# A change to a kernel

A Trainium2 kernel in raw Bass. Each change is traced through the code before it is run; then its result is given, and at the end why.

## The inputs

From the reference program:

~~~python
D_MODEL = 1024
BATCH = 1
SEQ = 2048
DEPTH = 1
HEAD_DIM = 64
A_HEADS = 8
B_HEADS = 8
B_KV_HEADS = 2
IDX_HEADS = 4
IDX_DIM = 64
TOPK_MAX = 256
WINDOW = 128
BLOCK = 128
N_BUCKETS = 32
MAX_DISTANCE = 128
D_FF = 3072
CONV_W = 3
LN_EPS = 1e-5
ALPHA = (2 * DEPTH) ** 0.25
BETA = (8 * DEPTH) ** -0.25
A_Q = A_HEADS * HEAD_DIM
A_KV = HEAD_DIM
IDX_Q = IDX_HEADS * IDX_DIM
IDX_K = IDX_DIM
IDX_W = IDX_HEADS
B_Q = B_HEADS * HEAD_DIM
B_KV = B_KV_HEADS * HEAD_DIM
GATE = 2 * D_MODEL
IN_SIZES = (A_Q, A_KV, A_KV, IDX_Q, IDX_K, IDX_W, B_Q, B_KV, B_KV, GATE)
IN_VALUE_SLOTS = (2, 8)
D_IN = sum(IN_SIZES)
SPLIT_POINTS = tuple(int(c) for c in np.cumsum(IN_SIZES)[:-1])
kernel_name = "hybrid_dsa_swa_sink_gated_deepnorm"
_drawn_inputs = setup_inputs
def setup_inputs(seed: int = 0) -> dict:
    key = jax.random.key(seed)
    ks = jax.random.split(key, 16)
    f32 = jnp.float32
    nrm = lambda k, shape, s: jax.random.normal(k, shape, f32) * s
    col_scale = jnp.concatenate([
        jnp.full((n,), BETA if idx in IN_VALUE_SLOTS else 1.0, f32)
        for idx, n in enumerate(IN_SIZES)])
    return {
        "x": nrm(ks[0], (BATCH, SEQ, D_MODEL), 1.0),
        "w_in": nrm(ks[1], (DEPTH, D_MODEL, D_IN), D_MODEL ** -0.5) * col_scale,
        "w_pa": nrm(ks[2], (DEPTH, A_Q, D_MODEL), A_Q ** -0.5 * BETA),
        "w_pb": nrm(ks[3], (DEPTH, B_Q, D_MODEL), B_Q ** -0.5 * BETA),
        "w_o": nrm(ks[4], (DEPTH, D_MODEL, D_MODEL), D_MODEL ** -0.5 * BETA),
        "attn_sinks": nrm(ks[5], (DEPTH, B_HEADS), 0.5),
        "rel_bias": nrm(ks[6], (N_BUCKETS, A_HEADS + B_HEADS), 0.5),
        "ln1_g": 1.0 + nrm(ks[7], (DEPTH, D_MODEL), 0.02),
        "ln1_b": nrm(ks[8], (DEPTH, D_MODEL), 0.02),
        "w_up": nrm(ks[9], (DEPTH, D_MODEL, 2 * D_FF), D_MODEL ** -0.5 * BETA),
        "conv_w": nrm(ks[10], (DEPTH, CONV_W, 2 * D_FF), CONV_W ** -0.5),
        "conv_b": nrm(ks[11], (DEPTH, 2 * D_FF), 0.02),
        "w_down": nrm(ks[12], (DEPTH, D_FF, D_MODEL), D_FF ** -0.5 * BETA),
        "ln2_g": 1.0 + nrm(ks[13], (DEPTH, D_MODEL), 0.02),
        "ln2_b": nrm(ks[14], (DEPTH, D_MODEL), 0.02),
    }
def setup_inputs(seed=0):
    import zlib
    import numpy as np
    out = dict(_drawn_inputs(seed))
    spreads = {}
    factors = {'w_pa': 4.281,
     'w_pb': 3.557,
     'w_o': 2.741,
     'attn_sinks': 29.528,
     'rel_bias': 7.048,
     'ln1_g': 7.754,
     'ln1_b': 8.184,
     'conv_b': 8.0,
     'ln2_g': 7.512,
     'ln2_b': 7.876}
    for name, (base, spread) in spreads.items():
        noise = np.random.default_rng([zlib.crc32(name.encode()), seed]).standard_normal(out[name].shape)
        drawn = base * np.exp(spread * noise) if base else spread * noise
        out[name] = __import__('jax').numpy.asarray(drawn.astype(out[name].dtype))
    for name, factor in factors.items():
        out[name] = (out[name] * factor).astype(out[name].dtype)
    return out
~~~

## The kernel

This version passes the check below. Parts that the changes do not touch are left out, as marked.

~~~python
from contextlib import ExitStack
import concourse.bass as bass
from concourse import mybir
ALU = mybir.AluOpType
ACT = mybir.ActivationFunctionType
AX = mybir.AxisListType
F32 = mybir.dt.float32
F32R = mybir.dt.float32r
BF16 = mybir.dt.bfloat16
I32 = mybir.dt.int32
P = 128
SEQ, DM, DH = 2048, 1024, 64
NB = SEQ // P
KT = DM // P
# ... lines 15 to 23 left out
C_QA, C_KA, C_QI, C_KI, C_WI, C_QB, C_KB, C_VB, C_G = 0, 512, 640, 896, 960, 964, 1476, 1604, 1732
# ... lines 25 to 27 left out
CH = 512
NCH = SEQ // CH
BAND = 384
class Stage:
# ... lines 32 to 36 left out
    def __exit__(self, *a):
        done = self.ctx.__exit__(*a)
        self.nc.clear_and_free_semaphores(self.sems)
        self.nc.all_engine_barrier()
        return done
    def sb(self, name, shape, dt):
        return self.ctx.enter_context(self.nc.sbuf_tensor(f"{self.name}_{name}", shape, dt))
    def ps(self, name, shape, dt=F32):
        return self.ctx.enter_context(self.nc.psum_tensor(f"{self.name}_{name}", shape, dt))
# ... lines 46 to 50 left out
def f32(ap):
    return ap.bitcast(F32)
def split3(pe, out, ahi, alo, bhi, blo, first, last):
    pe.matmul(out, ahi, bhi, start=first, stop=False)
    pe.matmul(out, ahi, blo, start=False, stop=False)
    return pe.matmul(out, alo, bhi, start=False, stop=last)
def stage_front(nc, xt, w_idx, w_main, rel, onehot, zt, mask, bands, ident, sca, khh, near, nearq, kva):
    with Stage(nc, "frt") as s:
# ... lines 59 to 61 left out
        M, NA = len(blocks), 5
# ... lines 63 to 66 left out
        NT, RW, RO = len(tiles), 3, 4
        xh = s.sb("xh", [P, 2, KT, CH], F32R)
        early = ExitStack()
        def first(name, shape, dt):
            return early.enter_context(nc.sbuf_tensor(f"frt_{name}", shape, dt))
        xr = first("xr", [P, 2, KT, CH], F32)
# ... lines 73 to 75 left out
        wr = first("wr", [P, RW, KT, P], F32)
        early.close()
        wl = s.sb("wl", [P, RW, KT, P], F32R)
# ... lines 79 to 84 left out
        ir = first("ir", [P, KT, WI], F32)
        early.close()
        il = first("il", [P, KT, WI], F32R)
        ih = first("ih", [P, KT, WI], F32R)
        oh = first("oh", [P, 2, BAND], F32)
        row = first("row", [16, 2, BAND], F32)
        val = first("val", [P, 16], F32)
        wt = first("wt", [IDX_HEADS, CH], F32)
        early.close()
        scb = s.sb("scb", [P, off[M] - off[HALF]], F32)
        qst = first("qst", [P, 2, IDX_HEADS, CH], F32R)
        klo = first("klo", [P, SEQ], F32R)
        rl = first("rl", [P, IDX_HEADS, CH], F32)
# ... lines 98 to 101 left out
        acc = s.ps("acc", [P, 4, CH])
# ... lines 103 to 106 left out
        S = {n: s.sem(n) for n in names}
# ... lines 108 to 123 left out
        plan = [("x", 0, 0), ("iw", 0, 0), ("x", 0, 1), ("iw", 1, 0), ("x", 1, 0), ("x", 1, 1)]
# ... lines 125 to 129 left out
        plan += columns(0) + moves(0) + [("tab", 0, 0), ("x", 2, 0), ("x", 2, 1)] + columns(1) + moves(1)
        plan += [("w", 0, 0), ("wt", 0, 0), ("x", 3, 0), ("x", 3, 1)]
        fill = columns(2)
        plan += fill[:2] + [("score", 0, 0)] + fill[2:4] + [("score", 1, 0)] + fill[4:6] + [("wt", 1, 0), ("w", 1, 0)] + fill[6:] + moves(2)
        fill = columns(3)
        for g in range(upto[0], upto[1]):
            plan += [("score", g, 0)] + fill[:3]
            fill = fill[3:]
            if g == upto[0] + 1:
                plan += [("wt", 2, 0), ("w", 2, 0)]
        plan += moves(3)
# ... lines 141 to 160 left out
        for j in range(NM):
            at.append((ends[j] + 4.0, ("evict", j, 0)))
# ... lines 163 to 181 left out
        plan += [op for t, op in sorted(at, key=lambda z: z[0])]
# ... lines 183 to 188 left out
        def _(sp):
            def load_x(i, h):
                a = i % 2
                if i == 2 or i == 3:
                    sp.wait_ge(S["cm"], 3 * (i - 1))
                elif i >= 4:
                    sp.wait_ge(S["mm"], x_free[i] + 1)
                sp.dma_start(xr[:, a, 4 * h:4 * h + 4, :], xt[x_chunk[i], :, 4 * h:4 * h + 4, :]).then_inc(lx[a][h], 16)
            def load_iw(h):
                sp.dma_start(ir[:, 4 * h:4 * h + 4, :], w_idx[:, 4 * h:4 * h + 4, :]).then_inc(S[f"iw{h}"], 16)
            def load_w(l):
                if l >= RW:
                    sp.wait_ge(S["mm"], final[l - RW] + 1)
                sp.dma_start(wr[:, l % RW], w_main[l % NT]).then_inc(S[f"lw{l % RW}"], 16)
            def store(j):
                l, a = items[j]
                r0, c0 = tiles[l % NT], x_chunk[x_load[j]] * CH
                sp.wait_ge(S["ev"], j + 1)
                sp.dma_start(zt[r0:r0 + P, c0:c0 + CH], out[:, j % RO, :]).then_inc(S[f"st{j % RO}"], 16)
            def fetch():
                sp.wait_ge(S["dd"], IDX_HEADS * len(work))
                for j in range(NM):
                    if tiles[items[j][0] % NT] == C_KA:
                        sp.wait_ge(S[f"st{j % RO}"], 16 * (j // RO + 1))
# ... lines 213 to 223 left out
            load_x(0, 0)
            load_iw(0)
            load_x(0, 1)
            load_iw(1)
            load_x(1, 0)
            load_x(1, 1)
# ... lines 230 to 235 left out
            for i in (2, 3):
                load_x(i, 0)
                load_x(i, 1)
# ... lines 239 to 242 left out
            for op, j, k in plan:
                if op == "lw":
                    load_w(j)
                elif op == "lx":
                    load_x(j, k)
# ... lines 248 to 253 left out
            for r in range(RO):
                sp.wait_ge(S[f"st{r}"], 16 * (NM // RO))
            sp.wait_ge(S["pre"], 16 * 7)
        @block.gpsimd
        def _(pool):
# ... lines 259 to 268 left out
            for op, j, k in plan:
                if op == "w":
                    pool.wait_ge(S["whd"], j + 1)
                    pool.tensor_tensor(wl[:, j % RW], wr[:, j % RW], f32(wh[:, j % RW]), ALU.subtract).then_inc(S["wld"], 1)
# ... lines 273 to 287 left out
        def _(act):
            counts = 0
            for op, j, k in plan:
                if op == "x":
                    a, kk = j % 2, slice(4 * k, 4 * k + 4)
                    act.wait_ge(lx[a][k], 16 * (j // 2 + 1))
                    act.activation(xh[:, a, kk, :], xr[:, a, kk, :], ACT.Copy).then_inc(S["xhd" if j < 4 else "xhp"], 1)
                elif op == "iw":
                    act.wait_ge(S[f"iw{j}"], 16)
                    act.activation(ih[:, 4 * j:4 * j + 4, :], ir[:, 4 * j:4 * j + 4, :], ACT.Copy).then_inc(S["iwh"], 1)
                elif op == "w":
                    act.wait_ge(S[f"lw{j % RW}"], 16 * (j // RW + 1))
                    act.activation(wh[:, j % RW], wr[:, j % RW], ACT.Copy).then_inc(S["whd"], 1)
                elif op == "move":
                    t, cs = k, slice(j * CH, (j + 1) * CH)
                    act.wait_ge(S["cm"], 3 * j + t + 1)
                    if t < 2:
                        if j >= 2:
                            act.wait_ge(S["dm"], IDX_HEADS * upto[j - 2])
                        act.activation(qst[0:DH, j % 2, 2 * t, :], acc[0:DH, t, :], ACT.Copy)
                        act.activation(qst[0:DH, j % 2, 2 * t + 1, :], acc[DH:P, t, :], ACT.Copy)
                        act.activation(qst[DH:P, j % 2, 2 * t + 1, :], acc[DH:P, t, :], ACT.Copy).then_inc(S["iev"], 1)
                    else:
                        if j:
                            act.wait_ge(S["tr"], j)
                        act.activation(wt[:], acc[DH:DH + IDX_HEADS, t, :], ACT.Copy)
                        act.activation(khh[0:DH, cs], acc[0:DH, t, :], ACT.Copy)
                        act.activation(khh[DH:P, cs], acc[0:DH, t, :], ACT.Copy).then_inc(S["iev"], 1)
# ... lines 316 to 322 left out
                elif op == "evict":
                    act.wait_ge(S["mm"], j + 1)
                    if j >= RO:
                        act.wait_ge(S[f"st{j % RO}"], 16 * (j // RO))
                    act.activation(out[:, j % RO, :], acc[:, j % 4, :], ACT.Copy).then_inc(S["ev"], 1)
                elif op == "count":
# ... lines 329 to 332 left out
                    act.activation(junk[:, counts % 2, 0:w], scores(k), ACT.Sign, scale=-1.0, bias=cand[:, k:k + 1].bitcast(F32),
# ... lines 334 to 336 left out
        def _(dve):
# ... lines 338 to 347 left out
            def low_columns(c, t):
                dve.wait_ge(S["iev"], 3 * c + t + 1)
                if t < 2:
                    even, odd = qst[:, c % 2, 2 * t, :], qst[:, c % 2, 2 * t + 1, :]
                    dve.tensor_tensor(even[DH:P], acc[0:DH, t, :], f32(even[0:DH]), ALU.subtract)
                    dve.tensor_tensor(odd[DH:P], acc[DH:P, t, :], f32(odd[DH:P]), ALU.subtract).then_inc(S["iq"], 1)
                else:
                    cs = slice(c * CH, (c + 1) * CH)
                    dve.wait_ge(S["kz"], 1)
                    dve.tensor_tensor(klo[0:DH, cs], acc[0:DH, t, :], f32(khh[0:DH, cs]), ALU.subtract).then_inc(S["iq"], 1)
# ... lines 358 to 434 left out
            for op, j, k in plan:
# ... lines 436 to 446 left out
                elif op == "wt":
                    dve.wait_ge(S["tr"], j + 1)
                    dve.tensor_scalar(wi[:, 4 * j:4 * j + 4, :], acc[:, 3, 0:4 * IDX_HEADS].rearrange("p (n h) -> p n h", n=4),
# ... lines 450 to 461 left out
        def _(pe):
            def column(c, t, k):
# ... lines 464 to 469 left out
                ins = split3(pe, acc[0:w, t, :], ih[:, k, f0:f0 + w], il[:, k, f0:f0 + w], xh[:, c % 2, k, :], xl[:, c % 2, k, :],
# ... lines 471 to 485 left out
            def main(j, k):
# ... lines 487 to 500 left out
                ins = split3(pe, acc[:, j % 4, :], wh[:, r, k, :], wl[:, r, k, :], xh[:, a % 2, k, :], xl[:, a % 2, k, :],
# ... lines 502 to 504 left out
            for op, j, k in plan:
# ... lines 506 to 512 left out
                elif op == "wt":
# ... lines 514 to 516 left out
                    for n in range(4):
                        ins = pe.transpose(acc[:, 3, n * IDX_HEADS:(n + 1) * IDX_HEADS], wt[:, n * P:(n + 1) * P],
# ... lines 519 to 524 left out
ORDER = "0 w 1 w 2 w 3 w 4 w 5 w 6 w 7 w 8 w 9 w 10 w 11 w 12 w 13 14 w 15 w w"
def stage_rest(nc, zt, mask, sinks, yt, ident, near, nearq, kva, pf, plo, phi, dg, y, den, M,
               x_in, w_pa, w_pb, w_o, ln1_g, ln1_b, x1, w_up, conv_w, conv_b, w_down, ln2_g, ln2_b, out):
    with Stage(nc, "rs") as s:
        NQ, PS, LAG = 4, 4, 3
        local = iter(range(NB))
        seq = [(1, next(local)) if o == "w" else (0, int(o)) for o in ORDER.split()]
        index = {b: i for i, b in enumerate(seq)}
        pairs = [2 if kind else n + 1 for kind, n in seq]
        first = [sum(pairs[:b]) for b in range(len(seq) + 1)]
        steps = [(b, i) for b in range(len(seq)) for i in range(pairs[b])]
# ... lines 536 to 544 left out
        names = ("lsn", "rnd", "kr", "kdone", "tp", "tpe", "vdone", "bhd", "bld", "c0", "c1", "c2", "cst",
                 "lq0", "lq1", "lm0", "lm1", "lm2", "lb0", "lb1", "qr", "qd", "kh", "kd", "vt", "vh", "vd", "sqd", "sqr", "dvl",
                 "dgd", "nm", "q2d", "std", "ex", "ph", "pl", "pv", "eva", "evd", "rc", "yd", "st0", "st1")
        S = {n: s.sem(f"a_{n}") for n in names}
        NQ, TQ, TB, R = 4, CH, 4, 3
        NU = NQ * KT
        NH, TH = 4, CH
        NS = FT
        G, RH = 3, 6
        NG = NS // G
        NK = NH * NS
        NP = 2 * NH * NG
        stat1, stat2, mv1, mv2, rstd1, rstd2, mhalf = (M[n] for n in ("stat1", "stat2", "mv1", "mv2", "rstd1", "rstd2", "mhalf"))
        woh, wor, wol, mh, mf, ml, xr, gb1, yh, yr, yl = (M[n] for n in ("woh", "wor", "wol", "mh", "mf", "ml", "xr", "gb1", "yh", "yr", "yl"))
        ph, pr, pl, sg = ([M[f"{n}{i}"] for i in range(R)] for n in ("ph", "pr", "pl", "sg"))
        acc, ur, uh, ul = ([M[f"{n}{i}"] for i in range(2)] for n in ("acc", "ur", "uh", "ul"))
        xh, xl, hh, hl, dr, dh, dl, c = (M[n] for n in ("xh", "xl", "hh", "hl", "dr", "dh", "dl", "c"))
        gb2, cw, cb, halo = (M[n] for n in ("gb2", "cw", "cb", "halo"))
        names = ("wr", "ws", "yld0", "yld1", "yr", "ys", "pr", "ps", "sgd", "ab", "md", "mr", "mu", "mo", "rd1", "dvl", "gb1",
                 "mhd", "ms1", "pw1", "od1", "gd",
                 "tr", "xhd", "xld", "cl", "gb2", "ul0", "ul1", "uhd", "uld", "dl0", "dl1", "dhd", "dsd", "um", "cs", "cv",
                 "ge", "hm", "hr", "hs", "dm", "da", "ms2", "pw2", "od2", "so0", "so1")
        T = {n: s.sem(n) for n in names}
        wl = [s.sem(f"wl{m}") for m in range(KT)]
        pld, gl = ([s.sem(f"{n}{i}") for i in range(R)] for n in ("pld", "gl"))
# ... lines 570 to 575 stand in the diff
        for q in range(NH):
            for t in range(NS):
                ffn_plan.append(("up", q, t))
                if t >= G and t % G < 2:
                    ffn_plan.append(("down", q, (t // G - 1, t % G, range(TB))))
            if q + 1 < NH:
                ffn_plan += [("turn", q + 1, g) for g in (0, 1)] + [("late", q, (NG - 1, 0, range(TB)))]
                ffn_plan += [("turn", q + 1, g) for g in (2, 3, 4, 5)] + [("down", q, (NG - 1, 1, range(2)))]
                ffn_plan += [("turn", q + 1, g) for g in (6, 7)] + [("down", q, (NG - 1, 1, range(2, TB)))]
        block = s.block()
        widest = index[0, NB - 1]
        last_block = len(seq) - 1
        done_by = max(index[kind, n] for kind in range(2) for n in range(TQ // P))
        def tops_of(b):
            kind, n = seq[b]
            if kind:
                return [(h, 0) for h in range(0, HEADS, 2)]
            return [(h, c) for h in range(HEADS) for c in range(-(-(n + 1) * P // CH))]
        plan, later, pend = [], [], []
        for b, (kind, n) in enumerate(seq):
# ... lines 596 to 599 left out
        def is_ready(op, b):
            n = seq[b][1]
            if op == "q":
                return b == len(asked) and (not asked or tick > asked[b - 1])
            if op == "kv":
                return n < 2 or nv >= first[index[1, n - 2] + 1]
# ... lines 606 to 612 left out
        while nv < len(steps):
            room, left = [], 2.2
            cur = steps[nl][0] if nl < len(steps) else len(seq)
            for b in range(min(len(seq), cur + NQ)):
                while pend[b] and left > 0.3 and is_ready(pend[b][0][0], b):
                    op, _, x = pend[b].pop(0)
                    if op == "q" or op == "kv":
                        asked[b] = tick
                        plan.append((op, b, x))
# ... lines 622 to 625 left out
                    elif op == "spread":
                        spread_at[b] = tick
                        left -= 0.5
                    elif op == "vt":
                        left = 0.0
                    else:
                        left -= 0.2 + (0.5 if seq[b][0] else min(CH, (seq[b][1] + 1) * P - x[1] * CH) / 1024.0)
            can = nl < len(steps) and not pend[steps[nl][0]] and spread_at[steps[nl][0]] + 1 < tick
            if can:
                plan.append(("logits", *steps[nl]))
                nl += 1
            plan += room[:1]
            if nv < (nl - LAG if can else nl):
                b, i = steps[nv]
                plan.append(("values", b, (i, 0)))
                plan += room[1:2]
                plan.append(("values", b, (i, 1)))
                plan += room[2:]
# ... lines 644 to 650 stand in the diff
            later = later[2:]
            tick += 1
        plan += later
        users, where = [], {}
        for op, b, x in plan:
            if op in ("top", "spread", "vt"):
                where[(op, b, x)] = len(users)
                users.append((op, b, x))
        tops = [u for u in users if u[0] == "top"]
        top_no = {u: i for i, u in enumerate(tops)}
        top_end = [1 + max(top_no[("top", b, x)] for x in tops_of(b)) for b in range(len(seq))]
        q_order = [b for op, b, x in plan if op == "q"]
        assert q_order == list(range(len(seq)))
        @block.sync
        def _(sp):
            def load_queries(b):
                kind, n = seq[b]
                c0 = C_QB if kind else C_QA
                if b >= 2:
                    sp.wait_ge(S["qd"], b - 1)
                for half in range(2):
                    sp.dma_start(kr[half * DH:(half + 1) * DH, b % 2, :].rearrange("p (h q) -> p h q", h=HEADS),
                                 zt[c0:c0 + HEADS * DH, n * P:(n + 1) * P].rearrange("(h d) q -> d h q", d=DH)
                                 ).then_inc(S[f"lq{b % 2}"], 16)
                if not kind and n >= 2:
                    if n >= 5:
                        sp.wait_ge(S["std"], first[index[0, n - 3] + 1])
# ... lines 678 to 688 left out
            def load_unit(u):
                q, m = u // KT, u % KT
                if u >= R:
                    sp.wait_ge(T["ab"], u - R + 1)
                for a, w in enumerate((w_pa, w_pb)):
                    sp.dma_start(pr[u % R][:, a], w[:, m * P:(m + 1) * P].rearrange("(k p) f -> p k f", p=P)).then_inc(pld[u % R], 16)
                if u >= R:
                    sp.wait_ge(T["md"], u - R + 1)
                for a in range(2):
                    r0 = C_G + a * DM + m * P
                    sp.dma_start(sg[u % R][:, a, :], zt[r0:r0 + P, q * TQ:(q + 1) * TQ]).then_inc(gl[u % R], 16)
            def load_y(q):
                if q:
                    sp.wait_ge(T["ab"], KT * q)
                for a in range(2):
                    sp.dma_start(yr[:, a], yt[a, :, q * TQ:(q + 1) * TQ].rearrange("(k p) t -> p k t", p=P)).then_inc(T[f"yld{a}"], 16)
            def load_res(v):
                sp.dma_start(xr[:, v % TB, :], x_in[v * P:(v + 1) * P, :]).then_inc(x0[v % TB], 16)
            def load_out(m):
                sp.dma_start(wor[:, :, m * P:(m + 1) * P], w_o[:, m * P:(m + 1) * P].rearrange("(k p) f -> p k f", p=P)).then_inc(wl[m], 16)
            def store_mid(q, t):
# ... lines 710 to 719 stand in the diff
                g, ch = p // 2 % NG, p % 2
                sp.dma_start(dr[:, ch], w_down[g * G * P:(g + 1) * G * P, ch * CH:(ch + 1) * CH]
                             .rearrange("(i p) d -> p i d", p=P)).then_inc(T[f"dl{ch}"], 16)
            def begin_tail():
                sp.wait_ge(S["std"], first[widest + 1])
                for i in (0, 1):
# ... lines 726 to 731 stand in the diff
            sp.wait_ge(S["c1"], 2)
            load_near(0)
            load_near(1)
            for op, b, x in plan:
                if op == "q" and b + 2 < len(seq):
                    load_queries(b + 2)
                elif op == "vt" and seq[b][1] + 2 < NB:
                    load_near(seq[b][1] + 2)
                elif op == "values" and b == widest and x == (NB - 1, 1):
                    begin_tail()
                elif op == "scale":
# ... lines 743 to 751 stand in the diff
            for m in range(1, 4):
                load_out(m)
            for q in range(NQ):
                for m in range(KT):
                    u = KT * q + m
                    if q and m == 0:
                        store_mid(q - 1, 0)
                        store_mid(q - 1, 1)
                    if u + R < NU:
                        load_unit(u + R)
# ... lines 762 to 773 stand in the diff
                            load_res(m)
                        elif m < 6:
                            sp.dma_start(gb1[:, m - 4, :], (ln1_g, ln1_b)[m - 4].broadcast_to([P, DM])).then_inc(T["gb1"], 16)
                if q + 1 < NQ:
                    load_y(q + 1)
            sp.wait_ge(T["ab"], NU)
            load_up(0)
            sp.wait_ge(T["md"], NU)
            for j in range(3):
                sp.dma_start(cw[:, j], conv_w[j].rearrange("(a t p) -> p a t", p=P, a=2), allow_slow_non_contiguous=True).then_inc(T["cl"], 16)
            sp.dma_start(cb[:], conv_b.rearrange("(a t p) -> p a t", p=P, a=2), allow_slow_non_contiguous=True).then_inc(T["cl"], 16)
            load_up(1)
            store_mid(NQ - 1, 0)
            store_mid(NQ - 1, 1)
            sp.wait_ge(T["uld"], 1)
            load_up(2)
            sp.wait_ge(T["mo"], NB)
            load_down(0)
# ... lines 792 to 796 left out
            for t in range(TB):
                sp.wait_ge(st[t], 16 * NQ)
            for i, v in enumerate((ln2_g, ln2_b)):
                sp.dma_start(gb2[:, i, :], v.broadcast_to([P, DM])).then_inc(T["gb2"], 16)
            for q in range(NH):
                for t in range(NS):
# ... lines 803 to 811 left out
                    if q and t < TB:
                        r0 = (q - 1) * TH + t * P
                        sp.wait_ge(T["od2"], (q - 1) * TB + t + 1)
                        sp.dma_start(out[r0:r0 + P, :], acc[(q - 1) % 2][:, t, :]).then_inc(T[f"so{(q - 1) % 2}"], 16)
                    if t == 2 * TB and q + 1 < NH:
                        if q:
                            sp.wait_ge(T[f"so{(q - 1) % 2}"], 16 * TB * ((q - 1) // 2 + 1))
                        load_x(q + 1)
            for b in range(TB):
                r0 = (NH - 1) * TH + b * P
                sp.wait_ge(T["od2"], (NH - 1) * TB + b + 1)
                sp.dma_start(out[r0:r0 + P, :], acc[(NH - 1) % 2][:, b, :]).then_inc(T[f"so{(NH - 1) % 2}"], 16)
# ... lines 824 to 826 left out
        def _(pool):
# ... lines 828 to 851 left out
            for op, b, x in plan:
                if op == "logits":
                    k = first[b] + x
                    pool.wait_ge(S["ph"], k + 1)
                    pool.tensor_tensor(plo[:, k % PS, :], pf[:, k % PS, :], f32(phi[:, k % PS, :]), ALU.subtract).then_inc(S["pl"], 1)
                elif op == "scale":
# ... lines 858 to 871 left out
        def _(act):
            def round_near(kind):
                if kind:
                    act.wait_ge(S["rnd"], 3)
                act.activation(bhi[:, kind], near[:, kind], ACT.Copy).then_inc(S["bhd"], 1)
            for half in range(2):
                act.activation(khh[half * DH:(half + 1) * DH], kva[0:DH], ACT.Copy).then_inc(S["kr"], 1)
            def queries(b):
                act.wait_ge(S[f"lq{b % 2}"], 32 * (b // 2 + 1))
                if b >= NQ:
                    act.wait_ge(S["std"], first[b - NQ + 1])
                act.activation(qst[:, b % NQ, :], kr[:, b % 2, :], ACT.Copy, scale=SCALE).then_inc(S["qr"], 1)
                act.activation(q2[0:DH, b % NQ, :], kr[0:DH, b % 2, :], ACT.Copy, scale=SCALE).then_inc(S["qr"], 1)
            def window_keys(n):
                act.wait_ge(S[f"lb{n % 2}"], 96 * (n // 2 + 1))
                act.wait_ge(S["c0"], 3)
                if n >= 2:
                    act.wait_ge(S["std"], first[index[1, n - 2] + 1])
                act.activation(khb[:, n % 2], kbr[:, n % 2, 0], ACT.Copy)
                act.activation(khb[:, 2 + n % 3], kbr[:, n % 2, 1], ACT.Copy).then_inc(S["kh"], 1)
            def window_values(n):
                act.wait_ge(S["vt"], n + 1)
                if n >= 2:
                    act.wait_ge(S["pv"], first[index[1, n - 2] + 1])
                src = sq[:, where[("vt", index[1, n], 0)] % 2, 0:2 * P].rearrange("p (v g d) -> p v g d", v=2, g=2)
                act.activation(vhb[:, n % 2, :, 0:DH], src[:, 0], ACT.Copy)
                act.activation(vhb[:, 2 + n % 3, :, 0:DH], src[:, 1], ACT.Copy).then_inc(S["vh"], 1)
            def exponential(k):
                act.wait_ge(S["std"], k + 1)
# ... lines 901 to 907 left out
                act.activation(phi[:, k % PS, :], pf[:, k % PS, :], ACT.Copy).then_inc(S["ph"], 1)
            def evict(b):
                act.wait_ge(S["pv"], first[b + 1])
                if b >= 2:
                    act.wait_ge(S[f"st{b % 2}"], 16 * (b // 2))
                oe = ov[:, 0:CH].rearrange("p (a e q) -> p a e q", a=2, e=2)
                for e in range(2):
                    rows = slice(e * DH, (e + 1) * DH)
                    act.activation(den[rows, b % 2, 0:2], oe[DH:P, :, e, :], ACT.Copy)
                    last = act.activation(y[rows, b % 2, 0:2], oe[0:DH, :, e, :], ACT.Copy)
                last.then_inc(S["eva"], 1)
            def round_values():
                for t in range(4):
                    act.wait_ge(S["tp"], t + 1)
                    src = banks[:, t * CH:(t + 1) * CH].rearrange("p (n c) -> p n c", n=4)
                    act.activation(vhi[:, 4 * t:4 * t + 4, 0:DH], src[:, :, DH:P], ACT.Copy).then_inc(S["tpe"], 1)
            def weights(u):
                act.wait_ge(pld[u % R], 32 * (u // R + 1))
                act.activation(ph[u % R][:], pr[u % R][:], ACT.Copy).then_inc(T["pr"], 1)
                act.wait_ge(gl[u % R], 32 * (u // R + 1))
                act.activation(sg[u % R][:], sg[u % R][:], ACT.Sigmoid).then_inc(T["sgd"], 1)
            def inputs(q):
                if q:
                    act.wait_ge(T["ab"], KT * q)
                else:
                    act.wait_ge(S["pv"], first[widest + 1])
                for a in range(2):
                    act.wait_ge(T[f"yld{a}"], 16 * (q + 1))
                    act.activation(yh[:, a], yr[:, a], ACT.Copy).then_inc(T["yr"], 1)
            for op, b, x in plan:
                if op == "q":
                    queries(b)
                    if b == 0:
                        round_near(0)
                        round_values()
                    elif b == 1:
                        round_near(1)
                elif op == "kv":
                    window_keys(seq[b][1])
                elif op == "vt":
                    window_values(seq[b][1])
                elif op == "logits":
                    exponential(first[b] + x)
                elif op == "spread":
# ... lines 952 to 961 stand in the diff
                    if u + 1 < NU and (m != 1 or q == 0):
# ... lines 963 to 971 stand in the diff
                    act.activation(mh[:, m, :], mf[:, m, :], ACT.Copy).then_inc(T["mr"], 1)
                if q + 1 < NQ:
                    inputs(q + 1)
            def round_up(k):
                act.wait_ge(T[f"ul{k % 2}"], 16 * (k // 2 + 1))
                act.activation(uh[k % 2][:], ur[k % 2][:], ACT.Copy).then_inc(T["uhd"], 1)
            def round_down(p):
                act.wait_ge(T[f"dl{p % 2}"], 16 * (p // 2 + 1))
                if p >= 2:
                    act.wait_ge(T["dm"], TB * (p - 1))
                act.activation(dh[:, p % 2], dr[:, p % 2], ACT.Copy).then_inc(T["dhd"], 1)
            def round_x(q, g):
                b, half = g // 2, g % 2
                act.wait_ge(T["tr"], q * 2 * TB + g + 1)
                act.activation(xh[:, 4 * half:4 * half + 4, b * P:(b + 1) * P],
                               ps[:, g % 4, :].rearrange("p (j f) -> p j f", j=4), ACT.Copy).then_inc(T["xhd"], 1)
            def centre(k, a):
# ... lines 989 to 991 left out
                act.activation(c[:, k % 2, a, :], up(k, a), ACT.Identity, scale=cw[:, 2, a, k % NS:k % NS + 1],
                               bias=cb[:, a, k % NS:k % NS + 1]).then_inc(T["cs"], 1)
            def gate(k):
# ... lines 995 to 999 left out
                act.activation(hh[:, k % RH, :], c[:, k % 2, 0, :], ACT.Copy).then_inc(T["hr"], 1)
# ... lines 1001 to 1021 left out
        def _(dve):
# ... lines 1023 to 1052 left out
            def top(b, x):
                kind, n = seq[b]
# ... lines 1055 to 1073 left out
            def negmax(b):
                kind, n = seq[b]
# ... lines 1076 to 1087 left out
            def evict(b):
                dve.wait_ge(S["pv"], first[b + 1])
                if b >= 2:
                    dve.wait_ge(S[f"st{b % 2}"], 16 * (b // 2))
                oe = ov[:, CH:QW].rearrange("p (a e q) -> p a e q", a=2, e=2)
                for e in range(2):
                    rows = slice(e * DH, (e + 1) * DH)
                    dve.tensor_copy(den[rows, b % 2, 2:4], oe[DH:P, :, e, :])
                    last = dve.tensor_copy(y[rows, b % 2, 2:4], oe[0:DH, :, e, :])
                last.then_inc(S["evd"], 1)
# ... lines 1098 to 1100 left out
                ties += 1
                ins.then_inc(T["dvl"], 1)
                dve.wait_ge(T["dvl"], ties)
            def weights(u):
                dve.wait_ge(T["pr"], u + 1)
                dve.tensor_tensor(pl[u % R][:], pr[u % R][:], f32(ph[u % R][:]), ALU.subtract).then_inc(T["ps"], 1)
            def inputs(q):
                for a in range(2):
                    dve.wait_ge(T["yr"], 2 * q + a + 1)
                    dve.tensor_tensor(yl[:, a], yr[:, a], f32(yh[:, a]), ALU.subtract).then_inc(T["ys"], 1)
            def gates(u):
                q, m = u // KT, u % KT
                dve.wait_ge(T["ab"], u + 1)
                dve.wait_ge(T["sgd"], u + 1)
                b = 4 * (q % 2) + 2 * (u % 2)
                for a in range(2):
                    dve.tensor_tensor(sg[u % R][:, a, :], ps[:, b + a, :], sg[u % R][:, a, :], ALU.mult).then_inc(T["gd"], 1)
                dve.wait_ge(T["gd"], 2 * (u + 1))
# ... lines 1119 to 1124 stand in the diff
                for i in range(2):
                    last = dve.bn_stats(stat[:, b, i, :], o[:, i * CH:(i + 1) * CH])
                tie(last)
                tie(dve.bn_aggr(mv[:, b, :], stat[:, b]))
                dve.tensor_scalar(mv[:, b, 1:2], mv[:, b, 1:2], EPS, None, ALU.add).then_inc(T[done], 1)
            def moments1(q, t):
                v, o = TB * q + t, xr[:, t, :]
                b = 4 * ((q + 1 + t // 2) % 2) + 2 * (t % 2)
                dve.wait_ge(T["mo"], v + 1)
                dve.wait_ge(x0[t], 16 * (q + 1))
                dve.scalar_tensor_tensor(o, o, ALPHA, ps[:, b:b + 2, :].rearrange("p a b -> p (a b)"), ALU.mult, ALU.add).then_inc(T["rd1"], 1)
                dve.wait_ge(T["rd1"], v + 1)
                spread_of(o, stat1, mv1, t, "ms1")
            def norm1(q, t):
                v, o = TB * q + t, xr[:, t, :]
                dve.wait_ge(T["pw1"], v + 1)
                tie(dve.scalar_tensor_tensor(o, o, mv1[:, t, 0:1], gb1[:, 0, :], ALU.subtract, ALU.mult))
                dve.scalar_tensor_tensor(o, o, rstd1[:, t:t + 1], gb1[:, 1, :], ALU.mult, ALU.add).then_inc(T["od1"], 1)
# ... lines 1143 to 1156 left out
            def conv(k, a):
# ... lines 1158 to 1161 left out
                dve.tensor_copy(halo[:, q % 2, a, t, :], src[:, TH - 2:TH])
# ... lines 1163 to 1165 left out
                tie(dve.scalar_tensor_tensor(o[:, 1:TH], src[:, 0:TH - 1], w1, o[:, 1:TH], ALU.mult, ALU.add))
                if q:
                    dve.scalar_tensor_tensor(o[:, 0:2], old, w0, o[:, 0:2], ALU.mult, ALU.add)
                dve.scalar_tensor_tensor(o[:, 2:TH], src[:, 0:TH - 2], w0, o[:, 2:TH], ALU.mult, ALU.add).then_inc(T["cv"], 1)
# ... lines 1170 to 1176 left out
            def add_down(q, g, ch, blocks):
                p = 2 * (q * NG + g) + ch
                for b in blocks:
                    o = acc[q % 2][:, b, ch * CH:(ch + 1) * CH]
# ... lines 1181 to 1185 left out
            def moments2(q, b):
                dve.wait_ge(T["da"], TB * (2 * (q + 1) * NG - 1) + b + 1)
                spread_of(acc[q % 2][:, b, :], stat2, mv2, b, "ms2")
            def norm2(q, b):
                o = acc[q % 2][:, b, :]
# ... lines 1191 to 1193 left out
            def add_last(b):
                for ch in range(2):
                    o = acc[(NH - 1) % 2][:, b, ch * CH:(ch + 1) * CH]
# ... lines 1197 to 1199 left out
                spread_of(acc[(NH - 1) % 2][:, b, :], stat2, mv2, b, "ms2")
            for op, b, x in plan:
                kind, n = seq[b]
                if op == "q":
                    dve.wait_ge(S["qr"], 2 * (b + 1))
                    dve.scalar_tensor_tensor(qst[DH:P, b % NQ, :], kr[DH:P, b % 2, :], SCALE, f32(qst[DH:P, b % NQ, :]),
                                             ALU.mult, ALU.subtract).then_inc(S["qd"], 1)
                    if b == 0:
                        low_near(0)
                        low_values()
                    elif b == 1:
                        low_near(1)
                elif op == "kv":
                    dve.wait_ge(S["kh"], n + 1)
                    dve.tensor_tensor(klb[0:DH, n % 2], kbr[0:DH, n % 2, 0], f32(khb[0:DH, n % 2]), ALU.subtract)
                    dve.tensor_tensor(klb[0:DH, 2 + n % 3], kbr[0:DH, n % 2, 1], f32(khb[0:DH, 2 + n % 3]), ALU.subtract).then_inc(S["kd"], 1)
                elif op == "vt":
                    src = sq[:, where[(op, b, x)] % 2, 0:2 * P].rearrange("p (v g d) -> p v g d", v=2, g=2)
                    dve.wait_ge(S["vh"], n + 1)
                    dve.tensor_tensor(vlb[:, n % 2, :, 0:DH], src[:, 0], f32(vhb[:, n % 2, :, 0:DH]), ALU.subtract)
                    dve.tensor_tensor(vlb[:, 2 + n % 3, :, 0:DH], src[:, 1], f32(vhb[:, 2 + n % 3, :, 0:DH]), ALU.subtract).then_inc(S["vd"], 1)
                elif op == "top":
                    top(b, x)
# ... lines 1223 to 1232 stand in the diff
                    else:
                        dve.wait_ge(S["evd"], b + 1)
                    dve.reciprocal(den[:, b % 2, x], den[:, b % 2, x]).then_inc(S["rc"], 1)
            dve.memset(mhalf[:], -0.5).then_inc(T["mhd"], 1)
            weights(1)
            for q in range(NQ):
                for m in range(KT):
# ... lines 1240 to 1250 stand in the diff
                    inputs(q + 1)
                moments1(q, 0)
                moments1(q, 1)
                norm1(q, 0)
                norm1(q, 1)
                if q + 1 < NQ:
                    weights(KT * (q + 1) + 1)
                else:
                    low_up(0)
                    for g in range(2 * TB):
                        low_x(0, g)
                moments1(q, 2)
# ... lines 1263 to 1272 stand in the diff
                    low_x(q, x)
                elif op == "up":
                    k = q * NS + x
                    if q and x < TB:
                        moments2(q - 1, x)
                    if x == NS - 1:
                        low_down(2 * (q * NG + NG - 1) + 1)
                    conv(k, 0)
                    conv(k, 1)
                    if k + 2 < NK:
                        low_up(k + 2)
                    value(k)
                    if q and x < TB:
                        if q == 1 and x == 0:
                            dve.wait_ge(T["gb2"], 32)
                        norm2(q - 1, x)
                    if x % G and x < NS - 1:
# ... lines 1290 to 1292 left out
            for b in range(TB):
                add_last(b)
                o = acc[(NH - 1) % 2][:, b, :]
# ... lines 1296 to 1299 left out
        def _(pe):
# ... lines 1301 to 1308 left out
            def bank(u):
                r = where[u]
                if r >= 2:
# ... lines 1312 to 1316 left out
                    else:
                        pe.wait_ge(S["vd"], seq[b][1] + 1)
                return r % 2
            def top(b, x):
                kind, n = seq[b]
# ... lines 1322 to 1343 left out
            def operands(b, i):
                kind, n = seq[b]
# ... lines 1346 to 1350 left out
            def logits(b, i):
                kind, n = seq[b]
                k = first[b] + i
# ... lines 1354 to 1384 left out
                last.then_inc(S["std"], 1)
            def values(b, i, g):
                k = first[b] + i
                kind, n = seq[b]
# ... lines 1389 to 1406 left out
            for op, b, x in plan:
                if op == "top":
                    top(b, x)
                elif op == "vt":
                    n = seq[b][1]
# ... lines 1412 to 1425 left out
            def turn(q, g):
                b, half = g // 2, g % 2
                k = q * NS
                if half == 0:
                    pe.wait_ge(ax[q % 2][b], 16 * (q // 2 + 1))
# ... lines 1431 to 1434 left out
                for j in range(4):
                    kk = 4 * half + j
                    last = pe.transpose(ps[:, g % 4, j * P:(j + 1) * P], acc[q % 2][:, b, kk * P:(kk + 1) * P], ident[:])
# ... lines 1438 to 1452 left out
            def mix(q, pair, k):
# ... lines 1454 to 1456 left out
                for t in (2 * pair, 2 * pair + 1):
                    for ch in range(2):
                        last = split3(pe, ps[:, b + 2 * (t % 2) + ch, :], mh[:, k, t * P:(t + 1) * P], ml[:, k, t * P:(t + 1) * P],
                                      woh[:, k, ch * CH:(ch + 1) * CH], wol[:, k, ch * CH:(ch + 1) * CH], k == 0, k == KT - 1)
# ... lines 1461 to 1524 left out
            pe.wait_ge(S["ex"], first[-1])
            for q in range(NQ):
                for m in range(KT):
                    products(KT * q + m)
                if q == 0:
                    pe.wait_ge(S["eva"], len(seq))
                    pe.wait_ge(S["evd"], len(seq))
# ... lines 1532 to 1556 left out
def build(nc, x, xt, w_idx, w_main, w_pa, w_pb, w_o, attn_sinks, rel_bias, ln1_g, ln1_b, w_up, conv_w, conv_b, w_down, ln2_g, ln2_b,
# ... lines 1558 to 1562 left out
    x1 = nc.dram_tensor("x1", (SEQ, DM), F32).ap()
    turns = ExitStack()
    def alias(*specs):
        held = [turns.enter_context(nc.sbuf_tensor(name, shape, dt)) for name, shape, dt in specs]
        turns.close()
        return held
    with nc.sbuf_tensor("ident", [P, P], F32) as ident:
# ... lines 1570 to 1577 left out
        def place(name, kb, shape, dt):
            if kb:
                turns.enter_context(nc.sbuf_tensor(f"before_{name}", [P, int(256 * kb)], F32))
            M[name] = turns.enter_context(nc.sbuf_tensor(f"m_{name}", shape, dt))
            turns.close()
        M = {}
        for name, kb, shape, dt in [
# ... lines 1585 to 1594 left out
                ("woh", 0, [P, KT, DM], F32R), ("wor", 32, [P, KT, DM], F32), ("wol", 32, [P, KT, DM], F32R),
# ... lines 1596 to 1617 left out
        with nc.sbuf_tensor("area", [P, area], F32):
# ... lines 1619 to 1621 left out
            with nc.sbuf_tensor("strip", [P, SEQ], F32):
                stage_front(nc, xt, w_idx, w_main, rel_bias, onehot, zt, mask, bands, ident, sca, khh, near, nearq, kva)
                stage_rest(nc, zt, mask, attn_sinks[0], yt, ident, near, nearq, kva, pf, plo, phi, dg, y, den, M,
                           x[0], w_pa[0], w_pb[0], w_o[0], ln1_g, ln1_b, x1, w_up[0], conv_w[0], conv_b[0], w_down[0], ln2_g, ln2_b, out[0])
# ... lines 1626 to 1673 left out
~~~

## The check

Each version is built for the chip and then run in the instruction-level simulator with its race detector on. The run must end, and the outputs must be finite and agree with the reference within bounds. A version can fail by a data race, a semaphore race, a deadlock, NaN or inf, wrong values, a read of memory that it has not written, or a refusal by the build. The simulator fills memory that was never written with NaN and refuses most reads of bytes that still belong to an earlier tile.

## Change 1, to the kernel above

~~~diff
--- before.py
+++ after.py
@@ -570,6 +570,7 @@
         x0, st = ([s.sem(f"{n}{i}") for i in range(TB)] for n in ("x0", "st"))
         ax = [[s.sem(f"ax{i}{b}") for b in range(TB)] for i in range(2)]
         NF = TB * (NP - 2)
+        out_at = [(), (), (0,), (1,), (2,), (3,), (4, 5), (6, 7)]
         def up(k, a):
             return ps[:, 2 * (k % 2) + a, :]
         ffn_plan = []
@@ -644,7 +645,13 @@
                 nv += 1
                 if i == pairs[b] - 1:
                     plan.append(("finish", b, 0))
-                    later += [("invert", b, a) for a in range(4)] + [("scale", b, 0)]
+                    done = [("invert", b, a) for a in range(4)] + [("scale", b, 0)]
+                    if b == len(seq) - 2:
+                        held = done
+                    elif b == len(seq) - 1:
+                        later += held + done
+                    else:
+                        later += done
             else:
                 plan += room[1:]
             plan += later[:2]
@@ -710,10 +717,12 @@
                 v = TB * q + t
                 sp.wait_ge(T["od1"], v + 1)
                 sp.dma_start(x1[v * P:(v + 1) * P, :], xr[:, t, :]).then_inc(st[t], 16)
+            def load_rows(q, b):
+                r0 = q * TH + b * P
+                sp.dma_start(acc[q % 2][:, b, :], x1[r0:r0 + P, :]).then_inc(ax[q % 2][b], 16)
             def load_x(q):
                 for b in range(TB):
-                    r0 = q * TH + b * P
-                    sp.dma_start(acc[q % 2][:, b, :], x1[r0:r0 + P, :]).then_inc(ax[q % 2][b], 16)
+                    load_rows(q, b)
             def load_up(k):
                 sp.dma_start(ur[k % 2][:], w_up[k % NS]).then_inc(T[f"ul{k % 2}"], 16)
             def load_down(p):
@@ -726,6 +735,9 @@
                     sp.wait_ge(S[f"st{i}"], 16 * sum(1 for b in range(done_by + 1) if b % 2 == i))
                 load_y(0)
                 load_unit(0)
+                sp.wait_ge(S["std"], first[-1])
+                load_unit(1)
+                load_unit(2)
             load_queries(0)
             sp.dma_start(snk[:], sinks.rearrange("(o h) -> o h", o=1).broadcast_to([P, HEADS])).then_inc(S["lsn"], 16)
             load_queries(1)
@@ -743,9 +755,6 @@
                     kind, n = seq[b]
                     sp.wait_ge(S["yd"], b + 1)
                     sp.dma_start(yt[kind, :, n * P:(n + 1) * P].rearrange("(a p) q -> p a q", p=P), y[:, b % 2]).then_inc(S[f"st{b % 2}"], 16)
-            sp.wait_ge(S["std"], first[-1])
-            load_unit(1)
-            load_unit(2)
             sp.wait_ge(S["st0"], 16 * NB)
             sp.wait_ge(S["st1"], 16 * NB)
             load_out(0)
@@ -762,12 +771,11 @@
                     if q and m == 0:
                         store_mid(q - 1, 2)
                         store_mid(q - 1, 3)
-                    if q and m == 2:
-                        for t in range(TB):
-                            sp.wait_ge(st[t], 16 * q)
-                            load_res(TB * q + t)
-                        if q == 1:
-                            load_x(0)
+                    if q and 2 <= m < 2 + TB:
+                        sp.wait_ge(st[m - 2], 16 * q)
+                        load_res(TB * q + m - 2)
+                        if q == 2:
+                            load_rows(0, m - 2)
                     if q == 0:
                         if m < 4:
                             load_out(m + 4)
@@ -952,10 +960,10 @@
                     act.wait_ge(S["nm"], 2 * b + x + 1)
                     act.activation(q2[DH:P, b % NQ, x * CH:(x + 1) * CH], sq[DH:P, where[(op, b, x)] % 2, :], ACT.Copy).then_inc(S["q2d"], 1)
                 elif op == "finish":
-                    if b == last_block:
+                    evict(b)
+                    if b == last_block - 1:
                         inputs(0)
                         weights(0)
-                    evict(b)
             for q in range(NQ):
                 for m in range(KT):
                     u = KT * q + m
@@ -963,9 +971,9 @@
                         weights(u + 1)
                     if q and m == 0:
                         weights(u + 2)
-                    if q == 0:
-                        act.wait_ge(wl[m], 16)
-                        act.activation(woh[:, :, m * P:(m + 1) * P], wor[:, :, m * P:(m + 1) * P], ACT.Copy).then_inc(T["wr"], 1)
+                    for o in out_at[m] if q == 0 else ():
+                        act.wait_ge(wl[o], 16)
+                        act.activation(woh[:, :, o * P:(o + 1) * P], wor[:, :, o * P:(o + 1) * P], ACT.Copy).then_inc(T["wr"], 1)
                     act.wait_ge(T["md"], u + 1)
                     if q and m == 0:
                         act.wait_ge(T["mo"], TB * q)
@@ -1119,6 +1127,8 @@
                 if q and m == 0:
                     dve.wait_ge(T["mo"], TB * q)
                 dve.tensor_tensor(mf[:, m, :], sg[u % R][:, 0, :], sg[u % R][:, 1, :], ALU.add).then_inc(T["md"], 1)
+            def low_mix(u):
+                m = u % KT
                 dve.wait_ge(T["mr"], u + 1)
                 dve.tensor_tensor(ml[:, m, :], mf[:, m, :], f32(mh[:, m, :]), ALU.subtract).then_inc(T["mu"], 1)
             def spread_of(o, stat, mv, b, done):
@@ -1223,10 +1233,10 @@
                 elif op == "max":
                     negmax(b)
                 elif op == "finish":
-                    if b == last_block:
+                    evict(b)
+                    if b == last_block - 1:
                         inputs(0)
                         weights(0)
-                    evict(b)
                 elif op == "invert":
                     if x < 2:
                         dve.wait_ge(S["eva"], b + 1)
@@ -1240,11 +1250,13 @@
                     u = KT * q + m
                     if (m > 1 or (m == 1 and q == 0)) and u + 1 < NU:
                         weights(u + 1)
-                    if q == 0:
-                        dve.wait_ge(T["wr"], m + 1)
-                        dve.tensor_tensor(wol[:, :, m * P:(m + 1) * P], wor[:, :, m * P:(m + 1) * P], f32(woh[:, :, m * P:(m + 1) * P]),
+                    for o in out_at[m] if q == 0 else ():
+                        dve.wait_ge(T["wr"], o + 1)
+                        dve.tensor_tensor(wol[:, :, o * P:(o + 1) * P], wor[:, :, o * P:(o + 1) * P], f32(woh[:, :, o * P:(o + 1) * P]),
                                           ALU.subtract).then_inc(T["ws"], 1)
-                    gates(u)
+                    if q == 0 or m > 1:
+                        gates(u)
+                        low_mix(u)
                 if q == 0:
                     dve.wait_ge(T["gb1"], 32)
                 if q + 1 < NQ:
@@ -1263,10 +1275,14 @@
                 moments1(q, 3)
                 if q + 1 < NQ:
                     weights(KT * (q + 1) + 2)
+                    for t in range(2):
+                        gates(KT * (q + 1) + t)
+                        norm1(q, 2 + t)
+                        low_mix(KT * (q + 1) + t)
                 else:
                     low_up(1)
-                norm1(q, 2)
-                norm1(q, 3)
+                    norm1(q, 2)
+                    norm1(q, 3)
             dve.wait_ge(T["cl"], 64)
             for op, q, x in ffn_plan:
                 if op == "turn":
~~~

### Trace

1. Hunks in order.
 - `out_at`: eight tuples, for `wl`, `woh`, `wol`, `wr`, `ws`.
 - `held`: block 30's `invert`/`scale` placed after block 31's `finish`; touches `den`, `y`, `rc`, `yd`, `st0/1`.
 - `load_rows` split from `load_x`: `acc`, `x1`, `ax`.
 - `begin_tail` gains the `std` wait and `load_unit(1)`, `load_unit(2)`: `pr1/2`, `sg1/2`, `pld`, `gl`; the same lines after the plan go.
 - SP: `load_res` and rows of `acc[0]` spread over m = 2..5, rows at q = 2.
 - ACT and DVE `finish`: `evict` first; `inputs(0)`, `weights(0)` at block 30.
 - ACT, DVE: weight rounding by `out_at`.
 - DVE: `low_mix` split out of `gates`; for q+1 the first two gates run before `norm1(q, 2)` and `norm1(q, 3)`.

2. Block numbers. `ORDER` gives tokens 0..25 as n, w pairs for n = 0..12, then 13 at 26, 14 at 27, w at 28, 15 at 29, w at 30 and 31. So `widest` = 29 and `last_block` = 31; blocks 30 and 31 are windows with 2 pairs each, hence four steps after `first[30]`.

3. Does holding block 30's tail break the two-slot rings? `evict(31)` waits `st1 >= 16*15`, the stores of blocks 1..29; `evict(30)` waits `st0 >= 16*15`, blocks 0..28. Neither needs block 30's store. Block 30 uses `y`/`den` slot 0 and block 31 slot 1. `later += held + done` emits 30 before 31, so `rc` and `yd` keep their count order. `held` is set at b = 30 before it is read at 31, and the closing `plan += later` flushes the remainder.

4. Can SP's new wait in `begin_tail` hang? It stands at `("values", 29, (15, 1))`. `load_y(0)` and `load_unit(0)` are issued before the wait. What SP still owes after it: `scale` stores of 29, 30, 31. The last query load, `load_queries(31)`, goes with op `q` of block 29; the last `load_near(15)` goes with `vt` of n = 13, block 28; both are earlier. The remaining logits, at most those of 30 and 31, need no further SP load.
 The PE path to the last logits could pass values of block 30 (needs `evict(29)`, which waits `st1 >= 16*14`, stores through 27) and values of 31,0 (needs `evict(30)`, stores through 28). Those scales were emitted during block 29's sixteen ticks. Only `evict(31)` needs store 29, and it follows all logits. `load_unit(1)` and `(2)` have u < R and take no wait. No cycle appears.

5. Is the moved load of units 1 and 2 a race? Formerly SP had passed `yd >= 32` in the plan's scale ops, so every value matmul was behind it; that implied wait is gone. Now only `std >= first[-1]` orders the writes to `pr1`, `pr2`, `sg1`, `sg2`. Up to four value steps, the last exponentials and the pool's `plo` can still run. `pf`, `phi`, `plo`, `dg`, `y`, `den` are passed separately from `M`; the placement table that would show an overlap with `vhb`, `vlb` or similar is left out. The `std` wait stood explicitly before these loads already, which names the logits' operands as the tenants, and the code uses `pv` instead where value operands are overwritten (`act.wait_ge(S["pv"], first[widest + 1])` before `yh`). No printed line shows an overlap; the point stays open as a residual risk.

6. `inputs(0)`/`weights(0)` at block 30. ACT: before the move, it ran after `evict(30)` and the last exponential, before `evict(31)`. With LAG 3, logits N-1 is planned in the tick of values N-4 = (30, 0), so `finish` 30 also follows the last logits. ACT's passed waits are therefore the same. DVE then waits `yr` and `pr` from ACT; the inverts of block 30 that used to precede carry only `eva >= 31`, and ACT's `evict(30)` is already ordered by `yr`. ACT waits `yld` and `pld[0]`, `gl[0]`, whose DMAs were issued before SP's new wait. Ordering holds.

7. `out_at`. Values 0..7 appear once each, ascending, so `wr >= o + 1` matches ACT's order and `ws` ends at 8. `load_out(7)` is issued at m = 3 after `load_unit(6)` (`ab >= 4`, `md >= 4`); ACT first asks for it at m = 7. Mixes on the printed PE lines come after all products of q = 0, so DVE's `gates(7)` does not wait on a mix.

8. Gates moved ahead of `norm1(q, 2)`. Take q = 0, u = 8. DVE: `weights(9)`, moments 2 and 3, `weights(10)`, `gates(8)`, `norm1(0,2)`, `low_mix(8)`, `gates(9)`, `norm1(0,3)`, `low_mix(9)`. `gates(8)` needs `ab >= 9`, `sgd >= 9`, `mo >= 4`; `moments1(0,3)` already waited `mo >= 4`. `low_mix(8)` needs `mr >= 9`: ACT at m = 0 does `weights(9)`, `weights(10)`, waits `md >= 9`, then rounds. Unit 10's load is issued at u = 7 on `ab >= 8`, `md >= 8`.
 SP at u = 8: stores of t = 0, 1, then `load_unit(11)` on `ab >= 9`, `md >= 9`, then stores of t = 2, 3 on `od1 >= 3, 4`. Neither gate waits on those stores. `if q == 0 or m > 1` skips units 8 and 9 in the loop, so none is doubled; last trip q = 3 keeps the old norms.

9. Does the earlier gate disturb PSUM? Units 8 and 9 use banks 4..7, where pair 0 of q = 0 lay; moments 0 and 1 have read them first. Moments 2 and 3 read banks 0..3, before the gates. `mf[:, 0]` is guarded by `mo`; `mf` is read in `low_mix` after `mr`, which follows `md`. The `ties` counter advances in program order as before.

10. `load_res` and rows. At q, m = 2..5: `st[m-2] >= 16*q`, then `xr` slot m-2 is refilled; the stores were issued at m = 0. `x0[t]` still gains 16 per q, as `moments1` expects. Rows of `acc[0]` at q = 2 read `x1` rows of v = 0..3 after `st[b] >= 32`, so those rows have landed. `ax[0][b]` gains a single 16 from these rows. `load_x(1)` still comes at q = 0, t = 8 of the FFN.

11. Weighing. Counts, ring slots and waits agree on every printed place. The riskiest new access is the DMA into `pr1/pr2/sg1/sg2` while the last values run; the line that orders it is `sp.wait_ge(S["std"], first[-1])`, sufficient if only logits operands lie there. The forecast is a pass, with a data race as the leading alternative.

Verdict before the run: it passes the check (chance of passing: 75 in 100).

### Result

The version passed the check.

## Why change 1 passed

A near version failed with a data race:

~~~text
RaceCondition: Single-core race (core 0)
READ(den) without proper synchronization with prior op WRITE(den) which is DVE instruction #1895, but this READ is only synchronized with DVE instructions through #1894.
Prior Instruction I-14337 : DVE Reciprocal wait:S[rs_a_evd]>=31 out=[dt.float32@den_set+256:[[1024, 128], [1, 128]]] in=[dt.float32@den_set+256:[[1024, 128], [1, 128]]]  update:S[rs_a_rc]++1
Current Instruction I-8894 :  PL TensorTensor wait:S[rs_a_rc]>=124 out=[dt.float32@y_set:[[1024, 128], [1, 512]]] in=[dt.float32@y_set:[[1024, 128], [1, 512]], dt.float32@den_set:[[1024, 128], [1, 512]]] op=AluOpType.mult  update:S[rs_a_yd]++1
~~~

From that version to this one:

~~~diff
--- before.py
+++ after.py
@@ -649,4 +649,6 @@
                     if b == len(seq) - 2:
                         held = done
+                    elif b == len(seq) - 1:
+                        later += held + done
                     else:
                         later += done
@@ -656,5 +658,5 @@
             later = later[2:]
             tick += 1
-        plan += held + later
+        plan += later
         users, where = [], {}
         for op, b, x in plan:
~~~

`rc` is a bare count, so it orders Pool's `scale` only if DVE issues the reciprocals in block order. Holding back block 30's tail is where that could break. `later += held + done` puts block 30's four inverts and its scale ahead of block 31's before `plan += later[:2]` takes anything. Pool's wait of 124 = 4 × 31 is therefore met only by the fourth invert of block 30.

The near version queued block 31's inverts at its `finish`, let `plan += later[:2]` take the first two, and then ran `plan += held + later`. Counts 121 and 122 came from block 31, and 123 and 124 from block 30's first two inverts. The message fits. The wait is `rc]>=124`, and DVE is synchronized through #1894. The racing `Reciprocal` #1895 waits `evd]>=31` and writes `den_set+256`, which is block 30, slot 0, `x` = 2. Pool's multiply reads all 512 of that slot's columns.

The deciding rule, that a counted wait covers only the increments issued up to that count, comes from the code and the message. In the kernel before the change, `later` was filled in finish order, which kept the same match. The DMA into units 1 and 2 beside the last value steps raised no report in the simulator; on a chip it is not run.

The trace in hindsight. Step 3 decided it: "emits 30 before 31, so `rc` and `yd` keep their count order". Pool's wait line is left out; the message supplies 124.

One statement in step 6 is false: the inverts of block 30 "carry only `eva >= 31`". Only `x` = 0 and 1 wait on `eva`; `x` = 2 and 3 take the `else` branch, `evd >= 31`. The conclusion there is unaffected. Step 4's "Those scales were emitted during block 29's sixteen ticks" holds for block 28 only: `later` gives up two entries each tick, so block 27's scale is emitted by the tick of block 28's `finish`. That is earlier still, and the conclusion of step 4 stands.

Step 5 rested on the unprinted placement table and stayed open; the run settles it for the simulator only. Step 6's plan position assumes no stall from unprinted readiness lines, and steps 7 and 9 rely on PE mix lines that are left out.

To carry over. When queued work for one block is postponed past another block's, write out the producer's new issue order and check that each counted wait is still met by its own block's increments, including entries already drained before the held ones are appended.
